# A change to a kernel

A Trainium2 kernel in raw Bass. Each change is traced through the code before it is run; then its result is given, and at the end why.

## The inputs

From the reference program:

~~~python
D_MODEL = 1024
BATCH = 1
SEQ = 128
DEPTH = 2
DEC_BATCH = 1
DEC_SEQ = 512
PAST_LEN = 128
GRID_W = 64
HEAD_DIM = 64
N_GROUPS = 4
GROUP_W = D_MODEL // N_GROUPS
MIX_W = N_GROUPS * GROUP_W
GROUP_HEADS = GROUP_W // HEAD_DIM
CHUNK = 128
NA_KH = 8
NA_KW = 16
NA_QB_W = 16
NA_KB_W = 2 * NA_KW
MLA_Q_RANK = D_MODEL // 4
MLA_KV_RANK = D_MODEL // 8
MLA_NOPE = 64
MLA_ROPE = 32
MLA_V = 64
MLA_SCALE = (MLA_NOPE + MLA_ROPE) ** -0.5
SWA_KV_HEADS = GROUP_HEADS // 2
SWA_GROUP = GROUP_HEADS // SWA_KV_HEADS
SWA_WIN = 128
PEER_HEADS = 8
PEER_N_KEYS = 128
PEER_TOPK = 16
PEER_HALF = 128
N_EXPERTS = PEER_N_KEYS * PEER_N_KEYS
Q_BLOCK = 128
TOKEN_BLOCK = 128
ROPE_BASE = 10000.0
LN_EPS = 1e-5
NEG_INF = -1e30
ALPHA = (2 * DEPTH) ** 0.25
BETA = (8 * DEPTH) ** -0.25
A_COLS = 2 * GROUP_W
B_COLS = 3 * GROUP_W
C_COLS = MLA_Q_RANK + MLA_KV_RANK + MLA_ROPE
D_COLS = (GROUP_HEADS + 2 * SWA_KV_HEADS) * HEAD_DIM
IN_COLS = A_COLS + B_COLS + C_COLS + D_COLS
~~~

The reference program's inputs, by name, type and shape:

~~~text
x_prompt: float32 [1, 128, 1024]
x_sample: float32 [1, 512, 1024]
cache_nat_k: float32 [1, 2, 4, 128, 64]
cache_nat_v: float32 [1, 2, 4, 128, 64]
cache_mla_ckv: float32 [1, 2, 128, 128]
cache_mla_krope: float32 [1, 2, 128, 32]
cache_swa_k: float32 [1, 2, 2, 128, 64]
cache_swa_v: float32 [1, 2, 2, 128, 64]
c: float32 [1, 1024]
c_ctx: float32 [1024]
w_in: float32 [2, 1024, 2208]
w_out: float32 [2, 1024, 1024]
out_norm_g: float32 [2, 1024]
w_ada: float32 [2, 1024, 6144]
b_ada: float32 [2, 6144]
ln1_g: float32 [2, 1024]
ln1_b: float32 [2, 1024]
ln2_g: float32 [2, 1024]
ln2_b: float32 [2, 1024]
a_norm_g: float32 [2, 256]
a_norm_b: float32 [2, 256]
a_w_s: float32 [2, 4, 128, 128]
a_b_s: float32 [2, 4, 128]
nat_rpb: float32 [2, 4, 15, 31]
mla_q_norm_g: float32 [2, 256]
mla_w_uq: float32 [2, 256, 384]
mla_kv_norm_g: float32 [2, 128]
mla_w_ukv: float32 [2, 128, 512]
swa_sinks: float32 [2, 4]
peer_w_q: float32 [2, 1024, 2048]
peer_sub_keys: float32 [2, 2, 128, 128]
peer_u: float32 [2, 16384, 1024]
peer_v: float32 [2, 16384, 1024]
~~~

## The kernel

This version passes the check below. Parts that the changes do not touch are left out, as marked.

~~~python
from contextlib import ExitStack
import numpy as np
import concourse.bass as bass
from concourse import mybir
F32 = mybir.dt.float32
U32 = mybir.dt.uint32
ACT = mybir.ActivationFunctionType
ALU = mybir.AluOpType
AX = mybir.AxisListType.X
ds = bass.ds
P = 128
DEPTH, D = 2, 1024
KD = D // P
SEQ, DEC_SEQ, GRID_W = 128, 512, 64
NLAT = DEC_SEQ // P
NBLK = 1 + NLAT
NSLOT = NBLK + 1
CTX = NSLOT - 1
H, HD, GW = 4, 64, 256
QR, KVR, NOPE, ROPE, VD = 256, 128, 64, 32, 64
CH = NOPE + ROPE
IN_COLS = 2 * GW + 3 * GW + QR + KVR + ROPE + 8 * HD
# ... lines 23 to 33 left out
SCALE = HD ** -0.5
MLA_SCALE = CH ** -0.5
# ... lines 36 to 38 left out
ROPE_COLS = 2 * ROPE + 2 * HD
# ... lines 40 to 44 left out
WP = KD * PIECE
IN_PIECES = -(-IN_COLS // PIECE)
Q_PIECES = 2 * PH * P // PIECE
RING = 8
# ... lines 49 to 67 left out
class Experts:
    def __init__(self, layer, block, first, heads, begin=False, end=False, ended=None):
        self.layer, self.block, self.first, self.heads = layer, block, first, heads
        self.begin, self.end, self.ended = begin, end, ended
# ... lines 72 to 81 left out
        self.before = block * PH + first + layer * (NBLK * PH)
    def target(self, share):
        return min(len(self.order), len(self.order) * share // 256)
    def landed(self, n):
        return self.before * (HEAD_ROWS // RING * 16) + (n // RING + 1) * 16
def build(nc, a):
    es = ExitStack()
    with es:
        def sb(name, shape, dt=F32):
            return es.enter_context(nc.sbuf_tensor(name, shape, dt))
        sems = []
        def sem(name):
            s = es.enter_context(nc.semaphore(name))
            sems.append(s)
            return s
# ... lines 97 to 103 left out
        W = sb("W", [P, W_COLS])
# ... lines 105 to 109 left out
        vD = sb("vD", [P, NSLOT, 2 * HD])
        toep = sb("toep", [P, H, ROWS * GRID_W])
        band = sb("band", [P, NLAT * P])
        ident = sb("ident", [P, P])
# ... lines 114 to 116 left out
        hT = sb("hT", [P, KD, P])
# ... lines 118 to 125 left out
        small = sb("small", [P, 64])
# ... lines 127 to 133 left out
        ring = sb("ring", [P, RING, D])
        x2e = sb("x2e", [P, D])
# ... lines 136 to 154 left out
        def part(n):
            v = aux[:, at[0]:at[0] + n]
            at[0] += n
            assert at[0] <= 5 * D
            return v
        w_uq = part(2 * H * CH).rearrange("p (k n) -> p k n", k=2)
        w_ukv = part(H * (NOPE + VD)).rearrange("p (h n) -> p h n", h=H)
        a_wT = part(H * P).rearrange("p (h n) -> p h n", h=H)
        a_g, a_bb = part(GW), part(GW)
        mq_g, mkv_g = part(QR), part(KVR)
        rope_t = part(ROPE_COLS)
        gz = part(2 * GW)
        vn = part(GW)
        ckvT = part(P)
        cqT = part(2 * P).rearrange("p (k n) -> p k n", k=2)
        kr = part(CH)
        cqn = part(QR)
        ckvn = part(KVR)
        ropeA = part(6 * HD)
# ... lines 174 to 176 left out
        ropeB = xs[:, 0:6 * HD]
        zr = xs[:, 6 * HD:12 * HD]
        hflat = hT[:, :, :].rearrange("p k n -> p (k n)")
        IN_ORDER = [2, 3, 4, 0, 1]
        KEYS = (NLAT + 1) * P
        qT = xs[:, 0:SP_A]
        qTC = xs[0:CH, SP_A:SP_A + H * P]
        sS = big[:, 0:2 * KEYS].rearrange("p (a n) -> p a n", a=2)
        pr = big[:, 2 * KEYS:4 * KEYS].rearrange("p (a n) -> p a n", a=2)
        prT = big[:, 4 * KEYS:6 * KEYS].rearrange("p (a n) -> p a n", a=2)
# ... lines 187 to 191 left out
        w_q = [W[:, c * WP:(c + 1) * WP].rearrange("p (k n) -> p k n", k=KD) for c in range(Q_PIECES)]
        Q_KEPT = 2
        Q_ORDER = list(range(Q_PIECES - Q_KEPT, Q_PIECES)) + list(range(Q_PIECES - Q_KEPT))
        assert (Q_PIECES - Q_KEPT) * WP >= KD * D and Q_PIECES * WP + D <= W_COLS
# ... lines 196 to 201 left out
        qsel = bc[:, 0:2, :].rearrange("p a (g t) -> p (a g) t", t=P)
# ... lines 203 to 205 left out
        sif = big[:, 512:768].rearrange("p (g k) -> p g k", k=TOPK)
        fv = big[:, 768:896].rearrange("p (h k) -> p h k", k=TOPK)
        fi = big[:, 896:1024].bitcast(U32).rearrange("p (h k) -> p h k", k=TOPK)
        fpart = big[:, 1024:1280].bitcast(U32).rearrange("p (a s) -> p a s", a=2)
        id_rc = big[:, 1280:1536].rearrange("p (a s) -> p a s", a=2)
        eidf = big[:, 1536:1664]
        fe = big[:, 1664:1792].rearrange("p (h k) -> p h k", k=TOPK)
        ps = es.enter_context(nc.psum_tensor("ps", [P, 8 * 512], F32))
# ... lines 214 to 219 stand in the diff
        stored = sem("stored")
        x2_stored = sem("x2_stored")
        piece_in = [sem(f"piece_in{i}") for i in range(5)]
        cache_in = sem("cache_in")
        pieces_used = sem("pieces_used")
        rows_out = sem("rows_out")
        row_sb = sem("row_sb")
        modr_in = sem("modr_in")
        dve_chain = sem("dve_chain")
# ... lines 229 to 257 left out
        s_done = sem("s_done")
# ... lines 259 to 262 left out
        prT_sb = sem("prT_sb")
        pv_done = sem("pv_done")
# ... lines 265 to 271 left out
        x2T_done = sem("x2T_done")
        x2T_sb = sem("x2T_sb")
        q_done = sem("q_done")
        q_sb = sem("q_sb")
        sc_done = sem("sc_done")
        sc_sb = sem("sc_sb")
        cent_done = sem("cent_done")
        expf_done = sem("expf_done")
# ... lines 280 to 285 stand in the diff
        used_pe = sem("used_pe")
        gelu_sel = sem("gelu_sel")
        w_ready = sem("w_ready")
        diag_done = sem("diag_done")
        end_in = sem("end_in")
        end_chain = sem("end_chain")
        end_var = sem("end_var")
        end_rstd = sem("end_rstd")
# ... lines 294 to 296 left out
        assert [s.num for s in sems] == list(all_sems)
        bias_stored = es.enter_context(nc.semaphore("bias_stored"))
        gath = [es.enter_context(nc.semaphore(f"gathered{i}")) for i in range(RING)]
# ... lines 300 to 303 left out
            def link(ins):
                n[0] += 1
                ins.then_inc(s, 1)
                eng.wait_ge(s, n[0])
# ... lines 308 to 314 left out
        def layer_norm(link, dve, x, g, b_, out, stats, agg, var, rs, var_sem, pow_sem, pow_n):
# ... lines 316 to 320 left out
            link(dve.tensor_scalar(x, x, agg[:, 0:1], rs, ALU.subtract, ALU.mult))
            link(dve.tensor_tensor(x, x, g, ALU.mult))
            return dve.tensor_tensor(out, x, b_, ALU.add)
        def experts_sync(sp, E):
            if E is not None and E.begin:
                sp.dma_start(eid_e[:, :], of_block(eid_dram, E.block)).then_inc(ids_in, 16)
                if E.ended is not None:
                    last_sum_in(sp, E.layer, E.ended, ended_tiles)
                sp.dma_start(x2e[:, :], of_block(x2_dram, E.block)).then_inc(e_in, 16)
                sp.dma_start(gates_e[:, :], of_block(gate_dram, E.block)).then_inc(e_in, 16)
# ... lines 331 to 336 left out
        def last_sum(dve, tiles):
            link = chain(dve, end_chain)
            link(dve.tensor_tensor(acc[:, :], acc[:, :], acc_ps, ALU.add))
            dve.wait_ge(end_in, 64)
            link(dve.tensor_tensor(acc[:, :], acc[:, :], tiles[1], ALU.mult))
            link(dve.scalar_tensor_tensor(acc[:, :], tiles[0], ALPHA, acc[:, :], ALU.mult, ALU.add))
# ... lines 343 to 347 left out
        def experts_sync_ended(sp, E):
            if E is not None and E.ended is not None:
                sp.wait_ge(end_done, 1)
                sp.dma_start(of_block(x_dram, E.ended), ended_tiles[0]).then_inc(end_stored, 16)
        def experts_gpsimd_ended(pool, E):
            if E is not None and E.ended is not None:
                last_sum_rstd(pool)
        def experts_vector_ended(dve, E):
            if E is not None and E.begin:
                if E.ended is not None:
# ... lines 358 to 360 left out
        def experts_sync_end(sp, E):
            if E is None:
                return
            if E.end:
                sp.wait_ge(used_dve, E.by_dve[-1])
                sp.wait_ge(used_pe, E.by_pe[-1])
                tiles = [ring[:, i, :] for i in range(4)]
# ... lines 368 to 370 left out
            if E.end or E.ended is not None:
                sp.wait_ge(end_stored, 16)
        def experts_gpsimd(pool, E):
            if E is None:
                return lambda share: None, lambda: None
            at = [0]
            if E.begin:
                pool.wait_ge(ids_in, 16)
            def gather_until(n):
                while at[0] < min(n, len(E.order)):
# ... lines 381 to 385 left out
                    if r >= RING:
                        q = E.order[r - RING]
                        if on_pe(q[0], q[2]):
                            pool.wait_ge(used_pe, E.by_pe[r - RING])
                        else:
                            pool.wait_ge(used_dve, E.by_dve[r - RING])
                    pool.indirect_dma_start(
                        ring[:, r % RING, :], None, a["peer_u"] if kind == "u" else a["peer_v"],
                        bass.IndirectOffsetOnAxis(ap=eid_s[:, h % 4, k:k + 1], axis=0)).then_inc(gath[r % RING], 16)
                    at[0] += 1
            gather_until(RING)
            def rows(share):
                gather_until(E.target(share) + RING)
            def finish():
                rows(256)
# ... lines 401 to 406 stand in the diff
            at = [0, 0]
            def rows(share):
                while at[0] < E.target(share):
                    r = at[0]
                    kind, h, k = E.order[r]
                    if kind == "u" and k == TOPK - 1:
                        if h >= 2:
                            act.wait_ge(w_ready, h - 1)
                        act.wait_ge(used_dve, E.by_dve[r])
                        act.activation(gel[:, h % 2, :], dots[:, h % 2, :], ACT.Gelu_apprx_tanh).then_inc(gelu_sel, 1)
                    if on_pe(kind, k):
# ... lines 418 to 421 left out
                        act.activation(diag[:, n % DIAGS, :], ident[:, :], ACT.Copy, scale=wsel[:, h % 2, k:k + 1]).then_inc(diag_done, 1)
# ... lines 423 to 425 left out
        def experts_tensor(pe, E):
            if E is None:
                return lambda share: None
            at = [0, E.begin]
            def rows(share):
                while at[0] < E.target(share):
                    r = at[0]
                    kind, h, k = E.order[r]
                    if on_pe(kind, k):
                        if at[1]:
                            at[1] = False
                            pe.wait_ge(acc_zero, 1)
                            for c in range(2):
                                zeroed = pe.matmul(acc_ps[:, c * 512:(c + 1) * 512], ident[:, :], acc[:, c * 512:(c + 1) * 512],
                                                   start=True, stop=False, skip_group_check=True)
                            zeroed.then_inc(acc_zero, 1)
                        pe.wait_ge(gath[r % RING], E.landed(r))
                        pe.wait_ge(diag_done, E.by_pe[r])
                        for c in range(2):
                            last = pe.matmul(acc_ps[:, c * 512:(c + 1) * 512], diag[:, (E.by_pe[r] - 1) % DIAGS, :],
                                             ring[:, r % RING, c * 512:(c + 1) * 512], start=False, stop=False, skip_group_check=True)
# ... lines 447 to 460 stand in the diff
                        if h >= 2:
                            dve.wait_ge(diag_done, (h - 1) * TOPK // BY_PE)
                        dve.wait_ge(gelu_sel, h + 1)
                        dve.tensor_tensor(wsel[:, h % 2, :], gel[:, h % 2, :], gates_e[:, ds((E.first + h) * TOPK, TOPK)], ALU.mult).then_inc(w_ready, 1)
                        dve.wait_ge(w_ready, h + 1)
                    if not on_pe(kind, k):
                        dve.wait_ge(gath[r % RING], E.landed(r))
# ... lines 468 to 474 stand in the diff
                                dve.wait_ge(acc_zero, 2)
                                at[1] = False
                            if E.by_dve[r] > 1:
                                dve.wait_ge(used_dve, E.by_dve[r] - 1)
                            dve.scalar_tensor_tensor(acc[:, :], ring[:, r % RING, :], wsel[:, h % 2, k:k + 1], acc[:, :],
                                                     ALU.mult, ALU.add).then_inc(used_dve, 1)
                    at[0] += 1
            def finish():
                rows(256)
                if E.end:
                    dve.wait_ge(used_dve, E.by_dve[-1])
                    dve.wait_ge(used_pe, E.by_pe[-1])
                    last_sum(dve, [ring[:, i, :] for i in range(4)])
            return rows, finish
        TOEP = H * NDR * GRID_W
        ring_flat = ring[:, :, :].rearrange("p r n -> p (r n)")
# ... lines 491 to 493 left out
        def start_sync(sp):
            sp.dma_start(condT[:, :, :], a["condT"]).then_inc(cond_in, 16)
            sp.dma_start(ident[:, :], a["c_ident"]).then_inc(loaded, 16)
# ... lines 497 to 518 left out
        def start_vector_piece(dve, c):
            if c == 0:
                dve.memset(neg_half[:, :], -0.5)
            if c == TOEP_MASK:
                dve.wait_ge(loaded, 16 * (3 + DEPTH))
                for l in range(DEPTH):
                    t = toepf[l].rearrange("p (r c) -> p r c", c=GRID_W)
                    dve.tensor_tensor(t, t, natmask.unsqueeze(1).broadcast_to([P, H * NDR, GRID_W]), ALU.add).then_inc(const_done, 1)
# ... lines 527 to 529 left out
        def step_modulation(L, E, first=False):
# ... lines 531 to 537 left out
            c0, c1 = CTX * P, (CTX + 1) * P
            SHARE = 240 // ADA_PIECES
            flat = mod_dram[L, :, :, :].rearrange("s m n -> s (m n)")
            with nc.Block() as block:
                @block.sync
                def _(sp):
# ... lines 544 to 556 left out
                    sp.dma_start(vB[:, CTX, :], a["natv"][L, :, :]).then_inc(cache_in, 16)
                    sp.dma_start(ktD[:, c0:c1], a["swakT"][L, :, :]).then_inc(cache_in, 16)
                    sp.dma_start(vD[:, CTX, :], a["swav"][L, :, :]).then_inc(cache_in, 16)
# ... lines 560 to 580 left out
                def _(pe):
# ... lines 582 to 600 left out
                    pe.transpose(bank(5, 2 * MOD), modr[:, :], ident[0:2 * MOD, 0:2 * MOD]).then_inc(modT_done, 1)
# ... lines 602 to 611 left out
                def _(pool):
                    rows, finish = experts_gpsimd(pool, E)
# ... lines 614 to 618 left out
                    finish()
                @block.vector
                def _(dve):
                    link = chain(dve, dve_chain)
                    rows, finish = experts_vector(dve, E)
                    dve.wait_ge(kv_ctx, 1)
                    dve.tensor_copy(ktC[0:NOPE, :, c0:c1], bank(3, parts=NOPE).rearrange("p (h n) -> p h n", h=H))
                    dve.tensor_copy(vC[:, CTX, :], bank(4, GW))
                    experts_vector_ended(dve, E)
                    for c in range(ADA_PIECES):
# ... lines 629 to 633 left out
                        ins = dve.tensor_tensor(mrow[:, c % NB, :], bank(c % NB, parts=2), brow[:, c % NB, :], ALU.add)
# ... lines 635 to 641 left out
                    finish()
            end_step()
        def step_input(L, b, context, weights, E):
            slot = ds(b * P, P)
            s = 0 if context else 1
            with nc.Block() as block:
                @block.sync
                def _(sp):
# ... lines 650 to 652 left out
                    if weights:
# ... lines 654 to 657 left out
                        for dst, src in ((w_uq, a["w_uq"][L, :, :].rearrange("p (k n) -> p k n", k=2)),
# ... lines 659 to 662 left out
                            sp.dma_start(dst, src).then_inc(loaded, 16)
# ... lines 664 to 666 left out
                    if context:
# ... lines 668 to 673 left out
                        sp.dma_start(a["o_swa_k"][0, L, :, :, :].rearrange("h t d -> t h d"),
                                     z[:, C_D + GW:C_D + GW + 2 * HD].rearrange("p (h d) -> p h d", h=2)).then_inc(stored, 16)
                        sp.dma_start(a["o_swa_v"][0, L, :, :, :].rearrange("h t d -> t h d"),
                                     z[:, C_D + GW + 2 * HD:IN_COLS].rearrange("p (h d) -> p h d", h=2)).then_inc(stored, 16)
# ... lines 678 to 689 left out
                def _(pe):
                    rows = experts_tensor(pe, E)
                    pe.wait_ge(x_loaded, 16)
                    for k in range(KD):
                        last = pe.transpose(ps[:, 4 * 512 + k * P:4 * 512 + (k + 1) * P], xs[:, k * P:(k + 1) * P], ident[:, :])
# ... lines 695 to 697 left out
                    for i, c in enumerate(IN_ORDER):
# ... lines 699 to 701 left out
                        for k in range(KD):
                            last = pe.matmul(bank(c, n), hT[:, k, :], w_in[c][:, k, :], start=(k == 0), stop=(k == KD - 1))
                        last.then_inc(z_done, 1)
                        rows(16 + 32 * (i + 1))
                        if i == 3:
                            pe.wait_ge(latent_n, 2)
                            pe.wait_ge(rope_done, 1)
                            for k in range(2):
                                pe.transpose(bank(5)[:, k * P:(k + 1) * P], cqn[:, k * P:(k + 1) * P], ident[:, :])
                            pe.transpose(bank(5)[:, 2 * P:3 * P], ckvn, ident[:, :])
                            pe.transpose(bank(5, parts=CH)[:, 3 * P:4 * P], kr, ident[:, :]).then_inc(latent_T, 1)
# ... lines 713 to 724 left out
                    for g in range(3):
                        last = pe.transpose(bank(5)[:, g * P:(g + 1) * P], zr[:, g * P:(g + 1) * P], ident[:, :])
                    last.then_inc(qkD_T, 1)
                    pe.wait_ge(vn_done, 1)
                    for h in range(H):
                        last = pe.matmul(bank(0, GW)[:, h * HD:(h + 1) * HD], a_wT[:, h, :], vn[:, h * HD:(h + 1) * HD], start=True, stop=True)
                    last.then_inc(mix_done, 1)
                    pe.wait_ge(z_act, 2)
                    for g in range(4):
                        last = pe.transpose(bank(1)[:, g * P:(g + 1) * P], z[:, C_B + g * P:C_B + (g + 1) * P], ident[:, :])
# ... lines 735 to 738 left out
                    for h in range(H):
                        last = pe.transpose(bank(0, parts=CH)[:, h * P:(h + 1) * P], qc[:, h * CH:(h + 1) * CH], ident[:, :])
# ... lines 741 to 743 left out
                def _(act):
# ... lines 745 to 747 left out
                    act.copy(z[:, 1536:2048], bank(3)).then_inc(z_act, 1)
# ... lines 749 to 753 left out
                    act.copy(z[:, 512:1024], bank(1)).then_inc(z_act, 1)
                    act.wait_ge(up_done, 1)
                    act.copy(ktC[0:NOPE, :, slot], bank(3, parts=NOPE).rearrange("p (h n) -> p h n", h=H))
                    act.copy(vC[:, ds(b, 1), :], bank(4, GW).unsqueeze(1))
                    act.wait_ge(qkD_T, 1)
                    act.copy(spill[:, SP_D:SP_D + 2 * P], bank(5)[:, 0:2 * P])
                    act.copy(ktD[:, slot], bank(5)[:, 2 * P:3 * P]).then_inc(spilled, 1)
                    act.wait_ge(qkB_T, 1)
                    act.copy(spill[:, SP_B:SP_B + 2 * P], bank(1)[:, 0:2 * P])
                    act.copy(ktB[:, :, slot], bank(1)[:, 2 * P:4 * P].rearrange("p (g n) -> p g n", g=2)).then_inc(spilled, 1)
                    rows(224)
                    act.wait_ge(qcT_done, 1)
                    act.copy(spill[0:CH, SP_C:SP_COLS], bank(0, parts=CH)).then_inc(spilled, 1)
                    rows(256)
                @block.gpsimd
                def _(pool):
                    link = chain(pool, pool_chain)
                    rows, finish = experts_gpsimd(pool, E)
                    def rope(out, src, nh, stride, half, first, tabs):
                        w = 2 * half
                        s4 = src.rearrange("p (h n) -> p h n", h=nh)
# ... lines 775 to 779 left out
                        pool.tensor_tensor(u4, s4[:, :, first:first + w], cos, ALU.mult)
                        pool.tensor_tensor(t4[:, :, 0:half], s4[:, :, first + half:first + w],
                                           sin[:, :, 0:half].broadcast_to([P, nh, half]), ALU.mult)
                        link(pool.tensor_tensor(t4[:, :, half:w], s4[:, :, first:first + half],
                                                sin[:, :, half:w].broadcast_to([P, nh, half]), ALU.mult))
                        return pool.tensor_tensor(o4[:, :, first:first + w], u4, t4, ALU.add)
# ... lines 786 to 794 left out
                    rope(zr, z[:, C_D:C_D + 6 * HD], 6, HD, HD // 2, 0, 2 * ROPE).then_inc(rope_done, 1)
# ... lines 796 to 802 left out
                    finish()
                @block.vector
                def _(dve):
                    link = chain(dve, dve_chain)
                    rows, finish = experts_vector(dve, E)
# ... lines 808 to 811 left out
                    for k in range(KD):
                        last = dve.tensor_scalar(hT[:, k, :], ps[:, 4 * 512 + k * P:4 * 512 + (k + 1) * P],
                                                 modb[:, s, KD + k:KD + k + 1], modb[:, s, k:k + 1], ALU.mult, ALU.add)
# ... lines 815 to 821 left out
                    link(dve.tensor_tensor_reduce(out=cqn, in0=z[:, C_C:C_C + QR], in1=z[:, C_C:C_C + QR], scale=1.0, scalar=0.0,
                                                  op0=ALU.mult, op1=ALU.add, accum_out=small[:, 1:2]))
                    link(dve.tensor_tensor_reduce(out=ckvn, in0=z[:, C_C + QR:C_C + QR + KVR], in1=z[:, C_C + QR:C_C + QR + KVR],
                                                  scale=1.0, scalar=0.0, op0=ALU.mult, op1=ALU.add, accum_out=small[:, 2:3]))
                    dve.tensor_scalar(ve[:, 1:2], small[:, 1:2], 1.0 / QR, EPS, ALU.mult, ALU.add)
                    dve.tensor_scalar(ve[:, 2:3], small[:, 2:3], 1.0 / KVR, EPS, ALU.mult, ALU.add).then_inc(var_done, 1)
# ... lines 828 to 833 left out
                    dve.scalar_tensor_tensor(cqn, z[:, C_C:C_C + QR], rstd[:, 1:2], mq_g, ALU.mult, ALU.mult).then_inc(latent_n, 1)
                    dve.scalar_tensor_tensor(ckvn, z[:, C_C + QR:C_C + QR + KVR], rstd[:, 2:3], mkv_g, ALU.mult, ALU.mult).then_inc(latent_n, 1)
                    dve.wait_ge(z_dve, 2)
                    dve.tensor_copy(vD[:, ds(b, 1), :], z[:, C_D + GW + 2 * HD:IN_COLS].unsqueeze(1))
# ... lines 838 to 847 left out
                    link(dve.tensor_scalar(vn, gz[:, GW:2 * GW], mv[:, 0:1], rstd[:, 0:1], ALU.subtract, ALU.mult))
                    link(dve.tensor_tensor(vn, vn, a_g, ALU.mult))
                    dve.tensor_tensor(vn, vn, a_bb, ALU.add).then_inc(vn_done, 1)
# ... lines 851 to 854 left out
                    for h in range(H):
                        last = dve.scalar_tensor_tensor(spill[:, SP_A + h * HD:SP_A + (h + 1) * HD], bank(0, GW)[:, h * HD:(h + 1) * HD],
                                                        a_b[:, h:h + 1], gz[:, h * HD:(h + 1) * HD], ALU.add, ALU.mult)
# ... lines 858 to 861 left out
                    finish()
            end_step()
        def step_attend_route(L, b, context, weights, E):
            nk = 1 if context else NLAT + 1
            k0 = 0 if context else 1
            sm = 0 if context else 1
            NH = 3 * H
            lat = NLAT * P
            G = 2 * PH
            HEAD_SHARE, tail, q_share, route_share = SHARES[E.heads if E is not None else PH]
# ... lines 872 to 875 left out
            assert ROUTE[-1] <= 256
            def before(i):
                return ((ROUTE[i - 1] if i else TAIL[-1]) + ROUTE[i]) // 2
            def operands(i):
                g, h = divmod(i, H)
                if g == 1:
                    return qTC[:, h * P:(h + 1) * P], ktC[:, h, :]
                if g == 0:
                    r = slice((h % 2) * HD, (h % 2 + 1) * HD)
                    return qT[r, SP_B + (h // 2) * P:SP_B + (h // 2 + 1) * P], ktB[r, h // 2, :]
                r = slice((h // 2) * HD, (h // 2 + 1) * HD)
                return qT[r, SP_D + (h % 2) * P:SP_D + (h % 2 + 1) * P], ktD[r, :]
            def values(i, s):
                g, h = divmod(i, H)
                if g == 2:
# ... lines 891 to 897 stand in the diff
                def _(sp):
                    experts_sync(sp, E)
                    def lay(dst, src, s):
                        sp.dma_start(dst, src).then_inc(s, 16)
                    lay(qT, spill_dram[ds(b, 1), :, 0:SP_A].rearrange("b p n -> (b p) n"), loaded)
                    lay(qTC, spill_dram[ds(b, 1), 0:CH, SP_C:SP_COLS].rearrange("b p n -> (b p) n"), loaded)
                    if not context:
                        lay(toep[:, :, :], toep_dram[L, :, :].rearrange("p (h n) -> p h n", h=H)[:, :, ds((2 * NLAT - 2 * b) * GRID_W, lat)], x_loaded)
                        lay(band[:, :], a["c_band"][:, ds(NLAT * P - b * P, lat)], x_loaded)
# ... lines 907 to 913 left out
                    if weights:
                        for i, c in enumerate(Q_ORDER[:Q_KEPT]):
                            lay(W[:, c * WP:(c + 1) * WP], a["w_q"][L, c, :, :], piece_in[i])
# ... lines 917 to 919 left out
                    sp.wait_ge(s_done, NH)
# ... lines 921 to 925 left out
                    for i, c in enumerate(Q_ORDER[Q_KEPT:]):
                        lay(W[:, c * WP:(c + 1) * WP], a["w_q"][L, c, :, :], piece_in[Q_KEPT + i])
# ... lines 928 to 930 left out
                    sp.dma_start(of_block(gate_dram, b), gates[:, :]).then_inc(stored, 16)
                    experts_sync_end(sp, E)
                    sp.wait_ge(stored, 64)
                @block.tensor
                def _(pe):
                    rows = experts_tensor(pe, E)
                    def score(i):
                        q, k = operands(i)
# ... lines 939 to 948 stand in the diff
                    score(0)
                    for i in range(NH):
                        if i + 1 < NH:
                            score(i + 1)
                        rows(i * HEAD_SHARE)
                        pe.wait_ge(exp_done, i + 1)
# ... lines 955 to 961 stand in the diff
                        for s in range(nk):
                            last = pe.matmul(out_of(i), prT[:, i % 2, s * P:(s + 1) * P], values(i, k0 + s),
                                             start=(s == 0), stop=(s == nk - 1))
                        last.then_inc(pv_done, 1)
                    rows(A_END)
                    pe.wait_ge(on_done, 1)
                    for k in range(KD):
                        last = pe.transpose(ps[:, k * P:(k + 1) * P], ob[:, k * P:(k + 1) * P], ident[:, :])
# ... lines 970 to 972 left out
                    for c in range(2):
                        for k in range(KD):
                            last = pe.matmul(bank(2 + c), hT[:, k, :], w_out[:, k, c * 512:(c + 1) * 512], start=(k == 0), stop=(k == KD - 1))
                        if c == 0:
                            rows(TAIL[1])
                    last.then_inc(y_done, 1)
                    rows(TAIL[3])
                    pe.wait_ge(x2_done, 1)
                    for k in range(KD):
                        last = pe.transpose(ps[:, k * P:(k + 1) * P], ob[:, k * P:(k + 1) * P], ident[:, :])
                    last.then_inc(x2T_done, 1)
                    pe.wait_ge(x2T_sb, 1)
# ... lines 985 to 993 stand in the diff
                        last.then_inc(q_done, 1)
                        rows(ROUTE[i])
                    pe.wait_ge(piece_in[Q_PIECES], 16)
                    for i, c in enumerate(Q_ORDER):
                        pe.wait_ge(q_sb, i + 1)
                        if i >= 2:
                            pe.wait_ge(sc_sb, i - 1)
                        for g in range(4):
                            last = pe.matmul(bank(i % 2)[:, g * P:(g + 1) * P], qsel[:, 4 * c + g, :], skT[:, g % 2, :], start=True, stop=True)
                        last.then_inc(sc_done, 1)
                    for i in range(4, 12):
                        rows(ROUTE[i])
                    rows(256)
# ... lines 1007 to 1015 stand in the diff
                        rows(i * HEAD_SHARE)
                        act.wait_ge(negmax, i + 1)
                        if i >= 2:
                            act.wait_ge(prT_done, i - 1)
                        if g == 2:
                            act.activation(small[:, 32 + h:33 + h], sinks[:, h:h + 1], ACT.Exp, bias=small[:, 16 + i:17 + i]).then_inc(sink_done, 1)
                        act.activation(pr[:, i % 2, 0:nk * P], src, ACT.Exp, bias=small[:, 16 + i:17 + i], scale=sc,
                                       accum_out=small[:, 36 + i:37 + i]).then_inc(exp_done, 1)
# ... lines 1024 to 1030 stand in the diff
                    act.copy(hflat, ps[:, 0:KD * P]).then_inc(oT_sb, 1)
                    rows(TAIL[3])
                    act.wait_ge(x2_done, 1)
                    act.wait_ge(x2T_done, 1)
                    act.copy(hflat, ps[:, 0:KD * P]).then_inc(x2T_sb, 1)
# ... lines 1036 to 1042 stand in the diff
                        act.copy(scores[:, 4 * c:4 * c + 4, :], bank(i % 2).rearrange("p (g n) -> p g n", n=PK)).then_inc(sc_sb, 1)
                    for i in range(4, 12):
                        rows(ROUTE[i])
                        if i == 10:
                            act.wait_ge(cent_done, 1)
                            act.activation(fe, fe, ACT.Exp).then_inc(expf_done, 1)
                    rows(256)
                @block.gpsimd
                def _(pool):
                    rows, finish = experts_gpsimd(pool, E)
# ... lines 1053 to 1059 left out
                    pool.tensor_tensor(rstd[:, :], ve[:, :], neg_half[:, :], ALU.pow).then_inc(rstd_done, 1)
                    rows(TAIL[0])
                    rows(TAIL[2])
                    pool.wait_ge(var_done, 2)
                    pool.tensor_tensor(rstd[:, 0:1], ve[:, 0:1], neg_half[:, 0:1], ALU.pow).then_inc(rstd_done, 1)
                    for i in range(12):
                        rows(ROUTE[i])
                    finish()
# ... lines 1068 to 1077 stand in the diff
                        sc = MLA_SCALE if g == 1 else SCALE
                        if not plain:
                            if i >= 2:
                                dve.wait_ge(exp_done, i - 1)
                            bias = toep[:, h, :] if g == 0 else band[:, :]
                            dve.scalar_tensor_tensor(sS[:, i % 2, 0:lat], ps[:, o:o + lat], sc, bias, ALU.mult, ALU.add)
                            link(dve.tensor_scalar_mul(sS[:, i % 2, lat:lat + P], ps[:, o + lat:o + lat + P], sc))
                            link(dve.reduce_max(mx, sS[:, i % 2, :], AX))
                            sc = 1.0
                        else:
                            link(dve.reduce_max(mx, ps[:, o:o + nk * P], AX))
                        if g == 2:
                            link(dve.tensor_scalar(mx, mx, sc, sinks[:, h:h + 1], ALU.mult, ALU.max))
                            sc = 1.0
                        dve.tensor_scalar_mul(nm, mx, -sc).then_inc(negmax, 1)
                    def finish(i):
                        g, h = divmod(i, H)
                        l = small[:, 36 + i:37 + i]
                        dve.wait_ge(exp_done, i + 1)
                        if g == 2:
                            dve.wait_ge(sink_done, h + 1)
                            link(dve.tensor_tensor(l, l, small[:, 32 + h:33 + h], ALU.add))
                        link(dve.reciprocal(small[:, 48 + i:49 + i], l))
                        dve.wait_ge(pv_done, i + 1)
                        dve.tensor_scalar_mul(ob[:, GW + i * HD:GW + (i + 1) * HD], out_of(i), small[:, 48 + i:49 + i]).then_inc(pv_used, 1)
                    if not context:
                        dve.wait_ge(x_loaded, 32)
                    negate_max(0)
                    for i in range(NH):
                        if i + 1 < NH:
                            negate_max(i + 1)
                        if i == 1:
# ... lines 1110 to 1112 left out
                        finish(i)
# ... lines 1114 to 1116 left out
                    if E is not None and E.ended is not None:
                        dve.wait_ge(end_stored, 16)
                    for g in range(4):
                        o = ob[:, g * GW:(g + 1) * GW]
                        last = dve.tensor_tensor_reduce(out=xa[:, g * GW:(g + 1) * GW], in0=o, in1=o, scale=1.0, scalar=0.0,
                                                        op0=ALU.mult, op1=ALU.add, accum_out=small[:, g:g + 1])
                    link(last)
                    dve.tensor_scalar(ve[:, :], small[:, 0:4], 1.0 / GW, EPS, ALU.mult, ALU.add).then_inc(var_done, 1)
                    dve.wait_ge(rstd_done, 1)
                    for g in range(4):
                        o = ob[:, g * GW:(g + 1) * GW]
                        last = dve.scalar_tensor_tensor(o, o, rstd[:, g:g + 1], og_bc[:, g * GW:(g + 1) * GW], ALU.mult, ALU.mult)
# ... lines 1129 to 1132 left out
                    link(dve.tensor_tensor(xa, ps[:, 2 * 512:4 * 512], bc[:, 0, :], ALU.mult))
                    link(dve.scalar_tensor_tensor(xa, xs[:, :], ALPHA, xa, ALU.mult, ALU.add))
# ... lines 1135 to 1138 left out
                    link(dve.tensor_tensor(ob, xs[:, :], sc2_bc, ALU.mult))
                    dve.tensor_tensor(ob, ob, sh2_bc, ALU.add).then_inc(x2_done, 1)
# ... lines 1141 to 1143 left out
                    def top16(vals, idx, src, src2, n, points):
                        for g in range(n):
                            last = dve.max(vals[:, g, 0:8], src[:, g, :])
                        link(last)
                        rows(points[0])
                        for g in range(n):
                            dve.max_index(idx[:, g, 0:8], vals[:, g, 0:8], src[:, g, :])
                            last = dve.match_replace(src2[:, g, :], vals[:, g, 0:8], src[:, g, :], -3e38)
# ... lines 1152 to 1166 left out
                    link(dve.tensor_tensor(cand.rearrange("p h (i j) -> p h i j", i=TOPK),
                                           sv2[:, :, 0, :].unsqueeze(3).broadcast_to([P, PH, TOPK, TOPK]),
                                           sv2[:, :, 1, :].unsqueeze(2).broadcast_to([P, PH, TOPK, TOPK]), ALU.add))
# ... lines 1170 to 1177 left out
                    for s in range(2):
                        link(dve.tensor_tensor(onehot, fpart[:, s, :].unsqueeze(2).broadcast_to([P, NSEL, TOPK]),
                                               iota16[:, :].unsqueeze(1).broadcast_to([P, NSEL, TOPK]), ALU.is_equal))
                        link(dve.tensor_tensor(oh4, oh4, sif2[:, :, s, :].unsqueeze(2).broadcast_to([P, PH, TOPK, TOPK]), ALU.mult))
                        link(dve.reduce_sum(id_rc[:, s, :], onehot, AX))
                        if s == 0:
                            rows(before(11))
                    link(dve.scalar_tensor_tensor(eidf, id_rc[:, 0, :], float(PK), id_rc[:, 1, :], ALU.mult, ALU.add))
                    dve.tensor_scalar(eid[:, :], eidf, first_row[:, 0:1], None, ALU.add).then_inc(route_done, 1)
                    dve.wait_ge(expf_done, 1)
                    link(dve.reduce_sum(small[:, 0:PH], fe, AX))
                    link(dve.reciprocal(small[:, 8:8 + PH], small[:, 0:PH]))
                    dve.tensor_tensor(gates[:, :].rearrange("p (h k) -> p h k", h=PH), fe,
                                      small[:, 8:8 + PH].unsqueeze(2).broadcast_to([P, PH, TOPK]), ALU.mult).then_inc(route_done, 1)
                    rows(ROUTE[11])
                    finish_experts()
            end_step()
        def step_experts_only(E):
            with nc.Block() as block:
                @block.sync
                def _(sp):
                    experts_sync(sp, E)
                    experts_sync_ended(sp, E)
                    sp.wait_ge(end_stored, 16)
                @block.tensor
                def _(pe):
# ... lines 1204 to 1209 stand in the diff
                    rows, finish = experts_gpsimd(pool, E)
                    experts_gpsimd_ended(pool, E)
# ... lines 1212 to 1218 stand in the diff
        def step_last_sum(L, b):
            tiles = ended_tiles
            with nc.Block() as block:
                @block.sync
                def _(sp):
                    last_sum_in(sp, L, b, tiles)
                    sp.wait_ge(end_done, 1)
                    sp.dma_start(of_block(x_dram, b), tiles[0]).then_inc(end_stored, 16)
# ... lines 1227 to 1238 left out
        for L in range(DEPTH):
            step_input(L, 1, False, True, Experts(L, 0, 0, 1, begin=True))
# ... lines 1241 to 1243 left out
            step_attend_route(L, 2, False, False, Experts(L, 1, 0, PH, begin=True, ended=0))
            with nc.Fori(2, LAST) as b:
                step_attend_route(L, b + 1, False, False, Experts(L, b, 0, PH, begin=True, ended=b - 1))
            if L + 1 < DEPTH:
                step_modulation(L + 1, Experts(L, LAST, 0, 2, begin=True, ended=LAST - 1))
                step_input(L + 1, 0, True, True, Experts(L, LAST, 2, 1))
                step_attend_route(L + 1, 0, True, True, Experts(L, LAST, 3, PH - 3, end=True))
            else:
                step_experts_only(Experts(L, LAST, 0, PH, begin=True, ended=LAST - 1))
# ... lines 1253 to 1259 left out
def _constants():
# ... lines 1261 to 1273 left out
    for dim in (ROPE, HD):
# ... lines 1275 to 1284 left out
def _layout(i):
# ... lines 1286 to 1294 left out
    dq = w[:, :, C_D:C_D + GW].reshape(L, D, H, HD)[:, :, [0, 2, 1, 3]].reshape(L, D, GW)
# ... lines 1296 to 1300 left out
    g["w_q"] = i["peer_w_q"].reshape(L, KD, P, Q_PIECES, PIECE).transpose(0, 3, 2, 1, 4).reshape(L, Q_PIECES, P, WP)
# ... lines 1302 to 1312 left out
    g["natkT"] = i["cache_nat_k"][0].reshape(L, 2, 2, P, HD).transpose(0, 2, 4, 1, 3).reshape(L, P, 2, P)
    g["natv"] = i["cache_nat_v"][0].transpose(0, 2, 1, 3).reshape(L, P, GW)
    g["swakT"] = i["cache_swa_k"][0].transpose(0, 1, 3, 2).reshape(L, P, P)
    g["swav"] = i["cache_swa_v"][0].transpose(0, 2, 1, 3).reshape(L, P, 2 * HD)
# ... lines 1317 to 1322 left out
_OUTS = [("o_y_prompt", (1, SEQ, D)), ("o_y_sample", (1, DEC_SEQ, D)), ("o_nat_k", (1, DEPTH, H, SEQ, HD)),
         ("o_nat_v", (1, DEPTH, H, SEQ, HD)), ("o_ckv", (1, DEPTH, SEQ, KVR)), ("o_krope", (1, DEPTH, SEQ, ROPE)),
         ("o_swa_k", (1, DEPTH, 2, SEQ, HD)), ("o_swa_v", (1, DEPTH, 2, SEQ, HD))]
# ... lines 1326 to 1339 left out
~~~

## The check

Each version is built for the chip and then run in the instruction-level simulator with its race detector on. The run must end, and the outputs must be finite and agree with the reference within bounds. A version can fail by a data race, a semaphore race, a deadlock, NaN or inf, wrong values, a read of memory that it has not written, or a refusal by the build. The simulator fills memory that was never written with NaN and refuses most reads of bytes that still belong to an earlier tile.

## Change 1, to the kernel above

~~~diff
--- before.py
+++ after.py
@@ -214,6 +214,11 @@
         def bank(i, n=512, parts=P):
             return ps[0:parts, i * 512:i * 512 + n]
         acc_ps = ps[:, 6 * 512:8 * 512]
+        x2_ps = ps[:, 4 * 512:6 * 512]
+        S_AT = [P, P + KEYS]
+        S_CUT = [512 - P, 1024 - P - KEYS]
+        PRT_AT = P + 2 * KEYS
+        assert PRT_AT + KEYS == 4 * 512
         loaded = sem("loaded")
         loaded2 = sem("loaded2")
         x_loaded = sem("x_loaded")
@@ -280,6 +285,7 @@
         route_done = sem("route_done")
         ids_in = sem("ids_in")
         e_in = sem("e_in")
+        x2_copied = sem("x2_copied")
         ids_staged = sem("ids_staged")
         acc_zero = sem("acc_zero")
         used_dve = sem("used_dve")
@@ -401,6 +407,11 @@
                 if E.end:
                     last_sum_rstd(pool)
             return rows, finish
+        def experts_x2_to_psum(act, E):
+            if E is not None:
+                if E.begin:
+                    act.wait_ge(e_in, 32)
+                act.copy(x2_ps, x2e[:, :]).then_inc(x2_copied, 1)
         def experts_scalar(act, E):
             if E is None:
                 return lambda share: None
@@ -447,14 +458,17 @@
                         last.then_inc(used_pe, 1)
                     at[0] += 1
             return rows
-        def experts_vector(dve, E):
+        def experts_vector(dve, E, in_psum=False):
             if E is None:
                 return lambda share: None, lambda: None
             at = [0, E.begin]
+            x2 = x2_ps if in_psum else x2e[:, :]
             def rows(share):
                 while at[0] < E.target(share):
                     r = at[0]
                     kind, h, k = E.order[r]
+                    if r == 0 and in_psum:
+                        dve.wait_ge(x2_copied, 1)
                     if r == 0 and E.begin:
                         dve.wait_ge(e_in, 32)
                     if kind == "v" and k == 0:
@@ -468,7 +482,7 @@
                         if kind == "u":
                             if k == 0 and h >= 2:
                                 dve.wait_ge(gelu_sel, h - 1)
-                            dve.tensor_tensor_reduce(out=ring[:, r % RING, :], in0=ring[:, r % RING, :], in1=x2e[:, :], scale=1.0, scalar=0.0,
+                            dve.tensor_tensor_reduce(out=ring[:, r % RING, :], in0=ring[:, r % RING, :], in1=x2, scale=1.0, scalar=0.0,
                                                      op0=ALU.mult, op1=ALU.add, accum_out=dots[:, h % 2, k:k + 1]).then_inc(used_dve, 1)
                         else:
                             if at[1]:
@@ -891,7 +905,7 @@
                     return vD[:, s, (h // 2) * HD:(h // 2 + 1) * HD]
                 return (vB, vC)[g][:, s, h * HD:(h + 1) * HD]
             def out_of(i):
-                o = (i % 2) * 1024 + 768
+                o = (i % 2) * HD
                 return ps[:, o:o + HD]
             with nc.Block() as block:
                 @block.sync
@@ -939,10 +953,10 @@
                         if i >= 2:
                             pe.wait_ge(exp_done, i - 1)
                             pe.wait_ge(pv_used, i - 1)
-                        o = (i % 2) * 1024
+                        o, cut = S_AT[i % 2], S_CUT[i % 2]
                         if nk > 1:
-                            pe.matmul(ps[:, o:o + lat], q, k[:, k0 * P:k0 * P + lat], start=True, stop=True)
-                            pe.matmul(ps[:, o + lat:o + lat + P], q, k[:, CTX * P:(CTX + 1) * P], start=True, stop=True).then_inc(s_done, 1)
+                            pe.matmul(ps[:, o:o + cut], q, k[:, k0 * P:k0 * P + cut], start=True, stop=True)
+                            pe.matmul(ps[:, o + cut:o + KEYS], q, k[:, k0 * P + cut:k0 * P + KEYS], start=True, stop=True).then_inc(s_done, 1)
                         else:
                             pe.matmul(ps[:, o:o + P], q, k[:, 0:P], start=True, stop=True).then_inc(s_done, 1)
                     pe.wait_ge(loaded, 32)
@@ -955,7 +969,7 @@
                         if i >= 1:
                             pe.wait_ge(prT_sb, i)
                         for s in range(nk):
-                            last = pe.transpose(ps[:, 2048 + s * P:2048 + (s + 1) * P], pr[:, i % 2, s * P:(s + 1) * P], ident[:, :])
+                            last = pe.transpose(ps[:, PRT_AT + s * P:PRT_AT + (s + 1) * P], pr[:, i % 2, s * P:(s + 1) * P], ident[:, :])
                         last.then_inc(prT_done, 1)
                         rows(i * HEAD_SHARE + HEAD_MID)
                         pe.wait_ge(prT_sb, i + 1)
@@ -985,9 +999,11 @@
                     for i, c in enumerate(Q_ORDER):
                         if weights or i >= Q_KEPT:
                             pe.wait_ge(piece_in[i], 16)
+                        if i >= 2:
+                            pe.wait_ge(q_sb, i - 1)
                         for g in range(4):
                             for k in range(KD):
-                                last = pe.matmul(bank(2 + c)[:, g * P:(g + 1) * P], w_q[c][:, k, g * P:(g + 1) * P], hT[:, k, :],
+                                last = pe.matmul(bank(2 + i % 2)[:, g * P:(g + 1) * P], w_q[c][:, k, g * P:(g + 1) * P], hT[:, k, :],
                                                  start=(k == 0), stop=(k == KD - 1))
                             if g == 1:
                                 rows(before(i))
@@ -1007,9 +1023,10 @@
                 @block.scalar
                 def _(act):
                     rows = experts_scalar(act, E)
+                    experts_x2_to_psum(act, E)
                     for i in range(NH):
                         g, h = divmod(i, H)
-                        o = (i % 2) * 1024
+                        o = S_AT[i % 2]
                         plain = nk == 1 or g == 1
                         src = ps[:, o:o + nk * P] if plain else sS[:, i % 2, :]
                         sc = (MLA_SCALE if g == 1 else SCALE) if plain else 1.0
@@ -1024,7 +1041,7 @@
                         act.wait_ge(prT_done, i + 1)
                         if i >= 2:
                             act.wait_ge(pv_done, i - 1)
-                        act.copy(prT[:, i % 2, 0:nk * P], ps[:, 2048:2048 + nk * P]).then_inc(prT_sb, 1)
+                        act.copy(prT[:, i % 2, 0:nk * P], ps[:, PRT_AT:PRT_AT + nk * P]).then_inc(prT_sb, 1)
                         rows(i * HEAD_SHARE + HEAD_MID)
                     rows(A_END)
                     act.wait_ge(oT_done, 1)
@@ -1036,7 +1053,7 @@
                     for i, c in enumerate(Q_ORDER):
                         rows(before(i))
                         act.wait_ge(q_done, i + 1)
-                        act.copy(qsel[:, 4 * c:4 * c + 4, :], bank(2 + c).rearrange("p (g t) -> p g t", t=P)).then_inc(q_sb, 1)
+                        act.copy(qsel[:, 4 * c:4 * c + 4, :], bank(2 + i % 2).rearrange("p (g t) -> p g t", t=P)).then_inc(q_sb, 1)
                         rows(ROUTE[i])
                     for i, c in enumerate(Q_ORDER):
                         act.wait_ge(sc_done, i + 1)
@@ -1068,10 +1085,10 @@
                 @block.vector
                 def _(dve):
                     link = chain(dve, dve_chain)
-                    rows, finish_experts = experts_vector(dve, E)
+                    rows, finish_experts = experts_vector(dve, E, in_psum=True)
                     def negate_max(i):
                         g, h = divmod(i, H)
-                        o = (i % 2) * 1024
+                        o = S_AT[i % 2]
                         mx, nm = small[:, i:i + 1], small[:, 16 + i:17 + i]
                         dve.wait_ge(s_done, i + 1)
                         plain = nk == 1 or g == 1
@@ -1204,6 +1221,7 @@
                     experts_tensor(pe, E)(256)
                 @block.scalar
                 def _(act):
+                    experts_x2_to_psum(act, E)
                     experts_scalar(act, E)(256)
                 @block.gpsimd
                 def _(pool):
@@ -1212,7 +1230,7 @@
                     finish()
                 @block.vector
                 def _(dve):
-                    rows, finish = experts_vector(dve, E)
+                    rows, finish = experts_vector(dve, E, in_psum=True)
                     experts_vector_ended(dve, E)
                     finish()
             end_step()
~~~

### Trace

1. Hunks in order.
 - PSUM names: `x2_ps` is columns 2048..3072 (banks 4, 5). KEYS = (4+1)*128 = 640, so `S_AT` = [128, 768], `S_CUT` = [384, 256], `PRT_AT` = 1408.
 - New semaphore `x2_copied`, and a ScalarE helper copying `x2e` to `x2_ps`.
 - `experts_vector` gains `in_psum`, a wait on `x2_copied`, and `in1=x2`.
 - `out_of(i)` moves to columns 0..64 or 64..128.
 - `score` uses `S_AT`/`S_CUT`; the probability transposes move to 1408..2048; q matmuls use `bank(2 + i % 2)` with a new wait on `q_sb`.
 - ScalarE: calls the helper, new score offsets, new transpose offset, new q bank.
 - VectorE: `in_psum=True` and new score offsets. `step_experts_only` gets the helper and `in_psum=True`.

2. Map of the new banks (512 fp32 columns each).
 - Bank 0: `out_of` 0..128, score slot 0 head 128..512.
 - Bank 1: slot 0 tail 512..768, slot 1 head 768..1024.
 - Bank 2: slot 1 tail 1024..1408, first transpose 1408..1536.
 - Bank 3: transposes 1536..2048.
 - Banks 4, 5: x2. Banks 6, 7: `acc_ps`.
 - The assert holds: 1408 + 640 = 2048. No byte ranges overlap.

3. Do the split matmuls cover the right keys? For a latent block, k0 = 1. Slot 0 writes ps 128..512 from keys 128..512, then ps 512..768 from keys 512..768. Slot 1 writes 768..1024 from keys 128..384, then 1024..1408 from keys 384..768. NSLOT*128 = 768 is the end, and CTX*128 = 640 follows the latent 512 keys directly, so the order equals the old one. Each output stays inside one bank. Values are right.

4. Does a shared bank break accumulation? The Trainium skill's PSUM page says a starting matmul clears the written bits over the whole bank in its quadrants. `out_of(i)` accumulates over `for s in range(nk)` with no other matmul between its trips; `rows` and `score` sit outside that loop. In the q loop `rows(before(i))` falls between g = 1 and g = 2, each a completed k group, and `rows` writes banks 6, 7. No open group loses its bits.

5. Who writes `x2_ps` before VectorE reads it? ScalarE waits `act.wait_ge(e_in, 32)` when `E.begin`; SP issues two DMAs of 16 on `e_in`, so 32 means both landed. When E does not begin, `x2e` stays from an earlier step. The copy increments `x2_copied`, and VectorE has `if r == 0 and in_psum: dve.wait_ge(x2_copied, 1)`. Later rows follow in the same program. `x2_copied` is made by `sem`, hence in `sems`; the clearing in `end_step` is left out. `step_input` and `step_modulation` keep SBUF `x2e`, as needed since they use banks 4 and 5. The reduce has one PSUM input (`in1`) with `in0` in SBUF, which is legal; the fp32 ScalarE write to PSUM is legal too. This closes.

6. Does the q reuse hold? Trip i = 2 overwrites bank 2 after `pe.wait_ge(q_sb, 1)`, which follows ScalarE's copy of trip 0; trip 3 waits for 2. Deadlock? ScalarE's copy 0 first needs `rows(before(0))`, and TensorE has by then passed `rows(ROUTE[0])` and `rows(ROUTE[1])`, which reach further. The wait is met. Before trip 0, bank 2 held y, read by VectorE before `x2_done`, which TensorE awaits. Closed.

7. Are byte-level reuses of scores and transposes ordered? `score(i)` for i >= 2 waits `exp_done` i-1 and `pv_used` i-1, covering head i-2 in the same slot. Transposes of head i wait `prT_sb` i. `out_of(i)` is reused at i+2, after `score(i+2)` waited `pv_used` i+1, that is, the finish of head i. By bytes this is clean.

8. Are the banks ordered as well? The Trainium skill's PSUM page states that TensorE writing and VectorE or ScalarE reading one bank and quadrant at once is a collision even at disjoint columns, and that the hardware does not arbitrate. First trips in a latent block: TensorE issues `score(0)`, which raises `s_done` to 1, then `score(1)` at i = 0 of the loop. For i = 1 the guard `if i >= 2` skips both waits; the `loaded` wait concerns operands. `score(1)` first writes 768..1024, in bank 1.

9. VectorE's `negate_max(0)` waits `s_done` >= 1, then reads ps 128..640 and 640..768: banks 0 and 1. So a VectorE read of bank 1 and a TensorE write of bank 1 have no edge between them, on the same 128 partitions. Does `dve.wait_ge(x_loaded, 32)` close it? It awaits two DMA loads of bias tables, not `score(1)`. Before the change slot 0 lay at 0..640 (banks 0, 1) and slot 1 at 1024..1664 (banks 2, 3), so this pair touched different banks.

10. A middle trip, group g = 1 (plain), i = 4. TensorE runs pv(4), VectorE finishes head 4, and `score(6)` starts after `exp_done` 5 and `pv_used` 5, writing banks 0 and 1. ScalarE may meanwhile run the exp of head 5 straight from ps 768..1408, banks 1 and 2, since `negmax` 6 was raised before VectorE's finish of head 4. `score(6)` waits only for `exp_done` 5, meaning heads 0..4. A second unordered pair in bank 1.

11. Other pairs of the same kind. pv(1) writes `out_of(1)` in bank 0 while VectorE's `negate_max(2)` may read slot 0 there: TensorE awaits `prT_sb` 2, which does not follow `negate_max(2)`. In bank 2, transposes of head i at 1408..1536 can meet VectorE reading slot 1 at 1024..1408 when i+1 is odd. The context block (nk = 1) holds the same bank 0 pair, since slot 0 is 128..256 and outputs are 0..128. On the last trip, i = 11, no `score(12)` follows; transpose(11) writes bank 2 after `exp_done` 12, by when slot 1 is no longer read.

12. Weighing: values, key order, accumulation bits, the x2 path and q reuse close. What stays open is bank sharing: packing two score slots, outputs and transposes into four banks without bank-wide waits. The pairs at `score(1)` against `negate_max(0)` and at `score(i+2)` against the exp of head i+1 are unordered in the printed code. The forecast is a PSUM bank conflict in the attention step; the remaining doubt is whether the detector, working by bank, sees accesses at disjoint columns.

Verdict before the run: it fails with a data race (chance of passing: 32 in 100).

### Result

The version failed with a data race.

~~~text
PsumBankConflict: PSUM bank conflict (core 0): PE WRITE(ps) and the earlier DVE READ(ps) both use PSUM bank 0, partitions 0-31, and nothing orders them: the earlier instruction is DVE instruction #64 and engine PE is only synchronized with DVE instructions through #63.
Prior Instruction I-1062 : DVE TensorReduce wait:S[s_done]>=3 out=[dt.float32@small_set+2:[[64, 128], [1, 1]]] in=[dt.float32@ps_set+128:[[4096, 128], [1, 128]]] op=AluOpType.max axis=AxisListType.X  update:S[dve_chain]++1
Current Instruction I-672 :  PE Matmult wait:S[prT_sb]>=2 out=[dt.float32@ps_set+64:[[4096, 128], [1, 64]]] in=[dt.float32@vB_set+64:[[1536, 128], [1, 64]], dt.float32@big_set+3200:[[3872, 128], [1, 128]]] start_tensor_calc=True stop_tensor_calc=True tile_size=(128, 128) tile_position=(0, 0)  update:S[pv_done]++1
~~~

## Trying a fix

Step 11 found this pair. PE's `Matmult` at ps+64 is pv(1), waiting only `prT_sb` >= 2; DVE instruction #64, the `TensorReduce` waiting `s_done` >= 3, is `negate_max(2)` on ps+128. Both use bank 0; the repair also closes the pairs of steps 9 and 10.

~~~diff
--- before.py
+++ after.py
@@ -216,8 +216,7 @@
         acc_ps = ps[:, 6 * 512:8 * 512]
         x2_ps = ps[:, 4 * 512:6 * 512]
-        S_AT = [P, P + KEYS]
-        S_CUT = [512 - P, 1024 - P - KEYS]
-        PRT_AT = P + 2 * KEYS
-        assert PRT_AT + KEYS == 4 * 512
+        PRT_AT = 2 * 512
+        OUT_AT = PRT_AT + KEYS
+        assert KEYS <= PRT_AT and OUT_AT + 2 * HD <= 4 * 512
         loaded = sem("loaded")
         loaded2 = sem("loaded2")
@@ -906,5 +905,5 @@
                 return (vB, vC)[g][:, s, h * HD:(h + 1) * HD]
             def out_of(i):
-                o = (i % 2) * HD
+                o = OUT_AT + (i % 2) * HD
                 return ps[:, o:o + HD]
             with nc.Block() as block:
@@ -954,8 +953,10 @@
                             pe.wait_ge(exp_done, i - 1)
                             pe.wait_ge(pv_used, i - 1)
-                        o, cut = S_AT[i % 2], S_CUT[i % 2]
+                        if i >= 1:
+                            pe.wait_ge(negmax, i)
+                        o = 0
                         if nk > 1:
-                            pe.matmul(ps[:, o:o + cut], q, k[:, k0 * P:k0 * P + cut], start=True, stop=True)
-                            pe.matmul(ps[:, o + cut:o + KEYS], q, k[:, k0 * P + cut:k0 * P + KEYS], start=True, stop=True).then_inc(s_done, 1)
+                            pe.matmul(ps[:, o:o + lat], q, k[:, k0 * P:k0 * P + lat], start=True, stop=True)
+                            pe.matmul(ps[:, o + lat:o + lat + P], q, k[:, CTX * P:(CTX + 1) * P], start=True, stop=True).then_inc(s_done, 1)
                         else:
                             pe.matmul(ps[:, o:o + P], q, k[:, 0:P], start=True, stop=True).then_inc(s_done, 1)
@@ -969,4 +970,5 @@
                         if i >= 1:
                             pe.wait_ge(prT_sb, i)
+                            pe.wait_ge(pv_used, i)
                         for s in range(nk):
                             last = pe.transpose(ps[:, PRT_AT + s * P:PRT_AT + (s + 1) * P], pr[:, i % 2, s * P:(s + 1) * P], ident[:, :])
@@ -1027,8 +1029,6 @@
                     for i in range(NH):
                         g, h = divmod(i, H)
-                        o = S_AT[i % 2]
-                        plain = nk == 1 or g == 1
-                        src = ps[:, o:o + nk * P] if plain else sS[:, i % 2, :]
-                        sc = (MLA_SCALE if g == 1 else SCALE) if plain else 1.0
+                        src = sS[:, i % 2, 0:nk * P]
+                        sc = 1.0
                         rows(i * HEAD_SHARE)
                         act.wait_ge(negmax, i + 1)
@@ -1089,5 +1089,5 @@
                     def negate_max(i):
                         g, h = divmod(i, H)
-                        o = S_AT[i % 2]
+                        o = 0
                         mx, nm = small[:, i:i + 1], small[:, 16 + i:17 + i]
                         dve.wait_ge(s_done, i + 1)
@@ -1103,5 +1103,9 @@
                             sc = 1.0
                         else:
-                            link(dve.reduce_max(mx, ps[:, o:o + nk * P], AX))
+                            if i >= 2:
+                                dve.wait_ge(exp_done, i - 1)
+                            link(dve.tensor_scalar_mul(sS[:, i % 2, 0:nk * P], ps[:, o:o + nk * P], sc))
+                            link(dve.reduce_max(mx, sS[:, i % 2, 0:nk * P], AX))
+                            sc = 1.0
                         if g == 2:
                             link(dve.tensor_scalar(mx, mx, sc, sinks[:, h:h + 1], ALU.mult, ALU.max))
~~~

Scores keep banks 0 and 1, read only by VectorE into `sS`; the `negmax` wait orders every rewrite. Transposes and outputs share banks 2 and 3, where `prT_sb` and the new `pv_used` wait order all three engines. The x2 copy stays in banks 4 and 5. New risks are a cycle through left-out `rows` calls, a left-out use of `big` in the context block, and a second fault in the later tail. The waits follow earlier VectorE program order, so passing is likely. Chance of passing: 82 in 100.

The patched version passed the check.

The pass confirms the bank order in the simulator; the patched version was not run on a chip. The patch cures the fault: outputs leave the score banks and `sS` takes ScalarE off them. It gives up the second PSUM score slot, and plain heads gain a copy. The new `negmax` wait adds an order only at `score(1)`: from `score(2)` on, the `pv_used` wait already follows VectorE's read of the head before, since `negate_max(i + 1)` comes before `finish(i)`. `pe.wait_ge(negmax, i + 2)` before the value product, under `if i + 1 < NH` because `negmax` ends at 12, could order the reported pair instead. It would not be enough: in the context block ScalarE's exp of head 2 also reads bank 0, and nothing would order pv(1) with it. No run tested a hunk alone.

## Why change 1 failed

The rule comes from the message and from the Trainium skill's PSUM page: two engines in one bank and quadrant collide even at disjoint columns. The page measures error 1004 and wrong reads, so a chip run in which the two accesses overlap in time would go wrong as well (not run). Before the change `out_of(1)` lay at 1792, in bank 3, away from head 2's scores in bank 0.

The trace in hindsight. The forecast was right, and step 11 reached the reported pair, context block included.

Step 12 ranked two other pairs first. Neither can occur where the run stopped: with `nk` = 1 slot 0 is 128..256 in bank 0 and slot 1 is 768..896 in bank 1. For latent blocks both stand by the code (not run), as does step 11's bank 2 pair. The patched version has none of them: `score(1)` waits for `negmax`, ScalarE's exp reads `sS`, and the transposes share no bank with the scores. The result settles step 12's doubt: the detector objects at disjoint columns. Step 5 left the clearing in `end_step` unseen.

To carry over. When PSUM regions are repacked, list the users of each 2 KiB bank and 32-partition quadrant, and check that waits, directly or through a chain, order every two accesses there by different engines, even where the columns are disjoint.
